# A change to a kernel

A Trainium2 kernel in Tile. Each change is traced through the code before it is run; then its result is given, and at the end why.

## The inputs

From the reference program:

~~~python
D_MODEL = 1024
BATCH = 1
SEQ = 256
DEPTH = 4
N_MIXERS = 3
ROPE_THETA = 500000.0
EPS = 1e-6
Q_BLOCK = 128
MASK_VALUE = -1e30
A_HEADS = 8
A_HEAD_DIM = D_MODEL // A_HEADS // 2
A_V_DIM = 2 * A_HEAD_DIM
A_ROT = A_HEAD_DIM // 4
B_HEADS = 16
B_Q_RANK = 384
B_KV_RANK = 256
B_NOPE = 64
B_ROPE = 32
B_V = 64
C_GROUPS = ((128, 1), (512, 4), (2048, 16))
C_HEADS = 16
C_HEAD_DIM = 64
C_ROT = C_HEAD_DIM // 4
C_BLOCK = 64
FFN_DIM = -(-8 * D_MODEL // (3 * 256)) * 256
N_A = (DEPTH + 2) // 3
N_B = (DEPTH + 1) // 3
N_C = DEPTH // 3
DEPTH_2 = 1
D_MIX = D_MODEL
D_SSM = D_MIX // 2
D_ATTN = D_MIX - D_SSM
SSM_GROUP = 16
N_SSM_GROUPS = D_SSM // SSM_GROUP
SSM_STATE = 64
DT_MIN = 1e-3
DT_MAX = 1e-1
HEAD_DIM = 64
N_HEADS = D_ATTN // HEAD_DIM
MOBA_BLOCK = 256
MOBA_TOPK = 3
Q_CHUNK = 16
D_FF = -(-8 * D_MODEL // (3 * 256)) * 256
RMS_EPS = 1e-6
_first_inputs = second_inputs
_narrow_inputs = second_inputs
_drawn_inputs = setup_inputs
def setup_inputs(seed=0):
    out = dict(first_inputs(seed))
    for name, value in second_inputs(seed + 1).items():
        if name != "x":
            out[name + "_2"] = value
    return out
def setup_inputs(seed=0):
    import zlib
    import numpy as np
    out = dict(_drawn_inputs(seed))
    spreads = {}
    factors = {'b_q_norm': 6.503}
    for name, (base, spread) in spreads.items():
        noise = np.random.default_rng([zlib.crc32(name.encode()), seed]).standard_normal(out[name].shape)
        drawn = base * np.exp(spread * noise) if base else spread * noise
        out[name] = jnp.asarray(drawn.astype(out[name].dtype))
    for name, factor in factors.items():
        out[name] = (out[name] * factor).astype(out[name].dtype)
    return out
~~~

## The kernel

This version passes the check below. Parts that the changes do not touch are left out, as marked.

~~~python
import math
from contextlib import ExitStack
import numpy as np
import concourse.bass as bass
from concourse import mybir
F32 = mybir.dt.float32
F32R = mybir.dt.float32r
AF = mybir.ActivationFunctionType
ALU = mybir.AluOpType
AX = mybir.AxisListType
S = 256
D = 1024
NT = 2
KC = 8
FFN = 2816
EPS = 1e-6
THETA = 500000.0
NEG = -1e30
CONST = {}
def _consts():
    cols = []
    def put(name, a):
        a = np.ascontiguousarray(a, np.float32).reshape(128, -1)
        CONST[name] = (sum(c.shape[1] for c in cols), a.shape[1])
        cols.append(a)
# ... lines 26 to 29 left out
    def rope(rot):
        inv = np.float32(THETA) ** (-np.arange(0, rot, 2, dtype=np.float32) / np.float32(rot))
        ang = np.arange(S, dtype=np.float32)[:, None] * inv.astype(np.float32)[None, :]
        return np.cos(ang), np.sin(ang)
    c, s = rope(16)
    for i, tk in enumerate(toks):
        put(f"cos{i}", np.concatenate([c, c], 1)[tk].reshape(NT, 128, 16).transpose(1, 0, 2))
        put(f"sin{i}", np.concatenate([-s, s], 1)[tk].reshape(NT, 128, 16).transpose(1, 0, 2))
# ... lines 38 to 49 left out
CONSTS = _consts()
def tile_kernel(ctx, tc, I, out, upto=99):
    nc = tc.nc
    V, A, T, G = nc.vector, nc.scalar, nc.tensor, nc.gpsimd
    ids = [0]
    def nm(s):
        ids[0] += 1
        return f"{s}_{ids[0]}"
    PS = bass.MemoryType.PSUM
    cp = ctx.enter_context(tc.tile_pool(name="cp", bufs=1))
    wr = ctx.enter_context(tc.tile_pool(name="wr", bufs=4))
    wh = ctx.enter_context(tc.tile_pool(name="wh", bufs=6))
    bp = ctx.enter_context(tc.tile_pool(name="bp", bufs=9))
    wk = ctx.enter_context(tc.tile_pool(name="wk", bufs=2))
    sp = ctx.enter_context(tc.tile_pool(name="sp", bufs=3))
    pp = ctx.enter_context(tc.tile_pool(name="pp", bufs=8, space=PS))
    dp = ctx.enter_context(tc.tile_pool(name="dp", bufs=2, space=bass.MemoryType.DRAM))
    BANKS = {"acc": 4, "E": 2, "T": 2}
    def psum(tag):
        return pp.tile([128, 512], F32, tag=tag, name=nm("ps" + tag), bufs=BANKS[tag])
    def big(shape, dt=F32):
        return bp.tile(shape, dt, tag="big", name=nm("big"))
    def work(shape, tag, dt=F32):
        n = int(np.prod(shape[1:]))
        tg, b = ("w05", 4) if n <= 128 else ("w1", 3) if n <= 256 else ("w2", 8) if n <= 512 else ("w4", 3)
        if tag == "aT":
            tg = "aT"
        return wk.tile(shape, dt, tag=tg, name=nm(tag), bufs=b)
    def small(w, tag="sm", bufs=None):
        kw = {} if bufs is None else {"bufs": bufs}
        return sp.tile([128, w], F32, tag=tag, name=nm(tag), **kw)
    def cs(t):
        return slice(t * 128, (t + 1) * 128)
    ncon = CONST["band"][0]
    con = cp.tile([128, ncon], F32, tag="con", name="con")
    x = cp.tile([128, NT, D], F32, tag="x", name="x")
    mhalf = cp.tile([128, 8], F32, tag="mhalf", name="mhalf")
    V.memset(mhalf, -0.5)
    gcol = cp.tile([128, 88], F32, tag="gcol", name="gcol")
    GAINS = {"attn_norm": 0, "ffn_norm": 32, "g_pre_ffn_2": 64, "g_pre_mix_2": 72, "final_norm": 80}
    xin = I["x"].rearrange("b (t p) d -> p (b t) d", p=128)
    def load_x(t, h):
        hs = slice(512 * h, 512 * h + 512)
        nc.sync.dma_start(x[:, t, hs], xin[:, t, hs])
    def load_gains(names):
        lo = GAINS[names[0]]
        rows = work([128, 128], "grow")
        n = 0
        for name in names:
            src = I[name].rearrange("(c p) -> c p", p=128) if name == "final_norm" else I[name].rearrange("l (c p) -> (l c) p", p=128)
            nc.sync.dma_start(rows[n:n + src.shape[0]], src)
            n += src.shape[0]
        pt = psum("T")
        T.transpose(pt[:, 0:n], rows[0:n], ident[0:n, 0:n])
        V.tensor_copy(gcol[:, lo:lo + n], pt[:, 0:n])
    def gains(name, i=0):
        return gcol[:, GAINS[name] + 8 * i:GAINS[name] + 8 * i + 8]
    def const(name, shape=None):
        o, w = CONST[name]
        return con[:, o:o + w]
    ident = const("ident")
    rope_t = [(const(f"cos{i}").rearrange("p (t r) -> p t r", t=NT), const(f"sin{i}").rearrange("p (t r) -> p t r", t=NT))
              for i in range(3)]
    rope_b = (const("cosb").rearrange("p (t r) -> p t r", t=NT), const("sinb").rearrange("p (t r) -> p t r", t=NT))
    def row(ap, width):
        g = work([128, width], "gb")
        nc.sync.dma_start(g, ap.partition_broadcast(128))
        return g
    def wload(src, kc, n):
        raw = wr.tile([128, kc, n], F32, tag="raw", name=nm("raw"))
        nc.sync.dma_start(raw, src.rearrange("(c p) n -> p c n", p=128))
        hi = wh.tile([128, kc, n], F32R, tag="hi", name=nm("hi"))
        lo = wh.tile([128, kc, n], F32R, tag="lo", name=nm("lo"))
        A.activation(hi, raw, AF.Copy)
        V.tensor_tensor(lo, raw, hi.bitcast(F32), op=ALU.subtract)
        return hi, lo
    waiting = []
    def pump(n=1):
        for _ in range(min(n, len(waiting))):
            waiting.pop(0)()
    def drain():
        pump(len(waiting))
    def mm3(o, xT, t, k0, unit, n, first, last):
        hi, lo = unit
        nk = hi.shape[1]
        for c in range(nk):
            a = xT[0][:, k0 + c, cs(t)]
            b = xT[1][:, k0 + c, cs(t)]
            T.matmul(o, a, hi[:, c, :n], start=(first and c == 0), stop=False)
            T.matmul(o, a, lo[:, c, :n], start=False, stop=False)
            T.matmul(o, b, hi[:, c, :n], start=False, stop=(last and c == nk - 1))
    def proj(xT, specs, consume, tmaj=False, kx=0, tags=(), mid=None):
        def units(spec):
            w, c0, n = spec
            nk = w.shape[0] // 128
            ku = 1024 // n if n <= 256 else 2
            for k in range(0, nk, ku):
                m = min(ku, nk - k)
                yield k, m, nk, w[k * 128:(k + m) * 128, c0:c0 + n], n
        if tmaj and len(specs) > 1 and sum(sp_[2] for sp_ in specs) > 512:
            proj(xT, specs[:1], consume, True, kx, tags[:1], mid)
            proj(xT, specs[1:], lambda i, t, p_: consume(i + 1, t, p_), False, kx, tags[1:])
        elif tmaj:
            us = []
            for sp_ in specs:
                us.append([])
                for k, m, nk, ap, n in units(sp_):
                    us[-1].append((k, nk, n, wload(ap, m, n)))
                    if mid and k == 0:
                        mid()
            for t in range(NT):
                for i, u in enumerate(us):
                    p_ = psum(tags[i][t] if i < len(tags) else "acc")
                    for k, nk, n, un in u:
                        mm3(p_[:, :n], xT, t, kx + k, un, n, k == 0, k + un[0].shape[1] == nk)
                        pump()
                    consume(i, t, p_[:, :n])
        else:
            for i, sp_ in enumerate(specs):
                p_ = [psum(tags[i][t] if i < len(tags) else "acc") for t in range(NT)]
                for k, m, nk, ap, n in units(sp_):
                    un = wload(ap, m, n)
                    for t in range(NT):
                        mm3(p_[t][:, :n], xT, t, kx + k, un, n, k == 0, k + m == nk)
                    pump()
                for t in range(NT):
                    consume(i, t, p_[t][:, :n])
    def outacc(acc, fT, lk, w, gk, nk, first, last, consume=None):
        us = []
        for k in range(0, nk, 2):
            m = min(2, nk - k)
            for n in range(2):
                un = wload(w[(gk + k) * 128:(gk + k + m) * 128, n * 512:(n + 1) * 512], m, 512)
                us.append((k, m, n, un))
                if not last:
                    for t in range(NT):
                        if acc[t][n] is None:
                            acc[t][n] = psum("acc")
                        mm3(acc[t][n], fT, t, lk + k, un, 512, first and k == 0, False)
                    pump()
        if last:
            for t in range(NT):
                for n in range(2):
                    if acc[t][n] is None:
                        acc[t][n] = psum("acc")
                    for k, m, nn, un in us:
                        if nn == n:
                            mm3(acc[t][n], fT, t, lk + k, un, 512, first and k == 0, k + m == nk)
                    consume(t, n, acc[t][n])
    class Chain:
        def __init__(self):
            self.last = None
        def __call__(self, *a, **kw):
            ins = T.matmul(*a, **kw)
            if self.last is not None:
                tc.add_manual_dep(ins.ins, self.last, mybir.DependencyInfo(mybir.DependencyClass.NoSync, mybir.DependencyReason.DATA),
                                  reason="bank order")
            self.last = ins.ins.name
    def newacc():
        return [[None, None] for _ in range(NT)]
    def rsq(o, ms, more=0.0):
        V.tensor_scalar(o, ms, more, EPS, op0=ALU.add, op1=ALU.add)
        G.tensor_tensor(o, o, mhalf[:, :o.shape[1]], op=ALU.pow)
    def split_out(dst, blocks, t, pt, scale=None):
        n = blocks.stop - blocks.start
        src = pt[:, :n * 128].rearrange("p (c q) -> p c q", c=n)
        hi, lo = dst[0][:, blocks, cs(t)], dst[1][:, blocks, cs(t)]
        if scale is None:
            A.activation(hi, src, AF.Copy)
            V.tensor_tensor(lo, src, hi.bitcast(F32), op=ALU.subtract)
        else:
            A.activation(hi, src, AF.Copy, scale=scale)
            V.scalar_tensor_tensor(lo, src, scale, hi.bitcast(F32), op0=ALU.mult, op1=ALU.subtract)
    def transp(pt, i, src):
        n = src.shape[1]
        T.transpose(pt[:n, i * 128:(i + 1) * 128], src, ident)
    def meansq(o, src, n):
        j = work([128, src.shape[1]], "junk")
        A.activation(j, src, AF.Square, scale=n ** -0.5, accum_out=o)
    def pair():
        return big([128, KC, S], F32R), big([128, KC, S], F32R)
    class Prep:
        def __init__(self, gain):
            self.hT = pair()
            self.r = small(NT, "r")
            self.ss = small(2 * NT, "ss")
            self.gain = gain
        def turn(self, t, h):
            pt = psum("acc")
            for i in range(4):
                transp(pt, i, x[:, t, 512 * h + 128 * i:512 * h + 128 * i + 128])
            c = slice(4 * h, 4 * h + 4)
            v4 = lambda z: z.rearrange("p (c q) -> p c q", c=4)
            xg = work([128, 512], "xg")
            V.tensor_tensor(v4(xg), v4(pt), self.gain[:, c].unsqueeze(2).to_broadcast([128, 4, 128]), op=ALU.mult)
            split_out(self.hT, c, t, xg)
        def half(self, t, h, late=0):
            hs = slice(512 * h, 512 * h + 512)
            self.turn(t, h)
            with tc.high_priority(-late):
                meansq(self.ss[:, 2 * t + h:2 * t + h + 1], x[:, t, hs], D)
                if h == 1:
                    rsq(self.r[:, t:t + 1], self.ss[:, 2 * t:2 * t + 1], self.ss[:, 2 * t + 1:2 * t + 2])
    def add_x(t, n, p_):
        xs = x[:, t, n * 512:(n + 1) * 512]
        V.tensor_tensor(xs, p_, xs, op=ALU.add)
    def add_to(nxt):
        def consume(t, n, p_):
            add_x(t, n, p_)
            nxt.half(t, n)
        return consume
    def ffn(P, gate, up, w_out, close, side=iter(())):
        hT, r = P.hT, P.r
        blocks = [(0, 256)] + [(256 + 512 * i, 512) for i in range(5)]
        acc = newacc()
        prev = None
        for bi, (c0, n) in enumerate(blocks):
            nk = n // 128
            sg = {}
            fT = (big([128, 4, S], F32R), big([128, 4, S], F32R))
            def cons(i, t, p_):
                if i == 0:
                    sg[t] = work([128, 512], "sg")
                    A.activation(sg[t][:, :n], p_, AF.Silu, scale=r[:, t:t + 1])
                else:
                    f = work([128, 512], "f")
                    V.scalar_tensor_tensor(f[:, :n], p_, r[:, t:t + 1], sg[t][:, :n], op0=ALU.mult, op1=ALU.mult)
                    def turn(fT=fT, nk=nk):
                        pt = psum("E")
                        for c in range(nk):
                            transp(pt, c, f[:, cs(c)])
                        split_out(fT, slice(0, nk), t, pt)
                    waiting.append(turn)
            proj(hT, [(gate[0], gate[1] + c0, n), (up[0], up[1] + c0, n)], cons, tmaj=(bi == 0), tags=("EE", "TT"))
            if prev is not None:
                outacc(acc, prev[0], 0, w_out, prev[1] // 128, prev[2], prev[1] == 0, False)
            prev = (fT, c0, nk)
            next(side, None)
            next(side, None)
        drain()
        nxt, consume = close()
        outacc(acc, prev[0], 0, w_out, prev[1] // 128, prev[2], False, True, consume)
        return nxt
    def rope(v, nh, r2, cos, sin, tag):
        a = work([128, nh, 2 * r2], tag + "a")
        b = work([128, nh, 2 * r2], tag + "b")
        bc = lambda u: u.unsqueeze(1).to_broadcast([128, nh, u.shape[1]])
        V.tensor_tensor(a, v, bc(cos), op=ALU.mult)
        V.tensor_tensor(b[:, :, 0:r2], v[:, :, r2:], bc(sin[:, 0:r2]), op=ALU.mult)
        V.tensor_tensor(b[:, :, r2:], v[:, :, 0:r2], bc(sin[:, r2:]), op=ALU.mult)
        V.tensor_tensor(v, a, b, op=ALU.add)
    def to_T2(dst, d0, src, n, t):
        def turn():
            pt = psum("T")
            for i in range(n):
                transp(pt, i, src[:, cs(i)])
            split_out(dst, slice(d0, d0 + n), t, pt)
        waiting.append(turn)
    def scores(outs, q, k, qs, ks):
        for i, (a, b) in enumerate(((0, 0), (1, 0), (0, 1))):
            for e, o in enumerate(outs):
                rows = slice(64 * e, 64 * e + 64)
                T.matmul(o, q[a][(rows,) + qs], k[b][(rows,) + ks], start=(i == 0), stop=(i == 2))
    def to_T(dst, d0, src, n, t, eng):
        def turn():
            pt = psum("T")
            for i in range(n):
                transp(pt, i, src[:, cs(i)])
            o = dst[:, d0:d0 + n, cs(t)]
            s_ = pt[:, :n * 128].rearrange("p (c q) -> p c q", c=n)
            if eng is A:
                A.activation(o, s_, AF.Copy)
            else:
                V.tensor_copy(o, s_)
        waiting.append(turn)
    def layer_a(P, i, j, close, mid=None):
        hT, r = P.hT, P.r
        li = 0.8 - 0.6 * math.exp(-0.3 * i)
        w = I["a_w_qkv"][j]
        vs = big([128, NT, D])
        qT, kT = pair(), pair()
        cos, sin = rope_t[0]
        wo = I["a_w_o"][j]
        sums, aTs = {}, {}
        def qk(hb):
            def consume(a, t, p_):
                dst = work([128, 512], "qs")
                A.activation(dst, p_, AF.Copy, scale=r[:, t:t + 1])
                rope(dst.rearrange("p (h d) -> p h d", d=64)[:, :, 0:16], 8, 8, cos[:, t], sin[:, t], "ra")
                to_T2((qT, kT)[a], 4 * hb, dst, 4, t)
            proj(hT, [(w, 512 * hb, 512), (w, 1024 + 512 * hb, 512)], consume, tmaj=(hb == 0),
                 tags=("EE",) if hb == 0 else (), mid=mid)
        def vproj(hb):
            def consume(a, t, p_):
                A.activation(vs[:, t, 512 * hb:512 * hb + 512], p_, AF.Copy, scale=r[:, t:t + 1])
            proj(hT, [(w, 2048 + 512 * hb, 512)], consume)
        def soft(hb):
            drain()
            for t in range(NT):
                s4 = sums[hb, t] = small(8, "s4")
                for dpi in range(2):
                    d0 = 4 * hb + 2 * dpi
                    E = [psum("E"), psum("E")]
                    st = small(12, "st")
                    p4 = work([128, 4, S], "p4")
                    for a in range(2):
                        scores([E[e][:, S * a:S * a + S] for e in range(2)], qT, kT, (d0 + a, cs(t)), (d0 + a, slice(0, S)))
                    for e in range(2):
                        heads(E[e], 2, S, 0.125, st[:, 2 * e:2 * e + 2], s4[:, 4 * e + 2 * dpi:4 * e + 2 * dpi + 2],
                              p4[:, 2 * e:2 * e + 2])
                    V.reciprocal(st[:, 4:6], s4[:, 4 + 2 * dpi:6 + 2 * dpi])
                    V.scalar_tensor_tensor(st[:, 6:8], s4[:, 2 * dpi:2 * dpi + 2], nlam, st[:, 4:6], op0=ALU.mult, op1=ALU.mult)
                    ap_ = work([128, 2, S], "ap")
                    for a in range(2):
                        V.scalar_tensor_tensor(ap_[:, a], p4[:, 2 + a], st[:, 6 + a:7 + a], p4[:, a], op0=ALU.mult, op1=ALU.add)
                    aTs[hb, t, dpi] = tr4([ap_[:, a, cs(c)] for a in range(2) for c in range(2)], A)
        def av(hb, oT):
            for t in range(NT):
                po, pm = psum("TE"[t]), Chain()
                s4 = sums[hb, t]
                for a in range(4):
                    for c in range(2):
                        pm(po[:, cs(a)], aTs[hb, t, a // 2][:, 2 * (a % 2) + c], vs[:, c, cs(4 * hb + a)], start=(c == 0), stop=(c == 1))
                sq = work([128, 512], "sq")
                A.activation(sq, po, AF.Square, scale=128 ** -0.5)
# ... lines 375 to 378 left out
                V.tensor_tensor(st[:, 0:4], st[:, 0:4], st[:, 4:8], op=ALU.mult)
                rsq(st[:, 8:12], st[:, 0:4])
                V.tensor_tensor(st[:, 12:16], st[:, 8:12], st[:, 4:8], op=ALU.mult)
                on = work([128, 512], "on")
                V.tensor_tensor(on.rearrange("p (a d) -> p a d", a=4), po.rearrange("p (a d) -> p a d", a=4),
                                st[:, 12:16].unsqueeze(2).to_broadcast([128, 4, 128]), op=ALU.mult)
                def turn(on=on, t=t):
                    pt = psum("T")
                    for a in range(4):
                        transp(pt, a, on[:, cs(a)])
                    split_out(oT, slice(4 * hb, 4 * hb + 4), t, pt, scale=sub)
                waiting.append(turn)
        qk(0)
        if i == 0:
            load_gains(["ffn_norm", "g_pre_ffn_2", "g_pre_mix_2", "final_norm"])
        lv = work([128, 256], "lamv")
        for q_, nme in enumerate(("a_lambda_q1", "a_lambda_k1", "a_lambda_q2", "a_lambda_k2")):
            nc.sync.dma_start(lv[:, 64 * q_:64 * q_ + 64], I[nme][j].partition_broadcast(128))
        lp = work([128, 128], "lamp")
        lv4 = lv.rearrange("p (a b d) -> p a b d", a=2, b=2)
# ... lines 399 to 405 left out
        sub = le[:, 3:4]
        nc.sync.dma_start(sub, I["a_subln"][j].rearrange("(p o) -> p o", o=1))
        V.tensor_scalar(sub, sub, 1.0 - li, None, op0=ALU.mult)
        soft(0)
# ... lines 410 to 416 left out
        av(1, oT)
        acc = newacc()
        outacc(acc, oT, 0, wo, 0, 4, True, False)
        drain()
        nxt, consume = close()
        outacc(acc, oT, 4, wo, 4, 4, False, True, consume)
        return nxt
    def tr4(blocks, eng, aT=None):
        pt = psum("T")
        for c, b in enumerate(blocks):
            transp(pt, c, b)
        if aT is None:
            aT = work([128, 4, 128], "aT")
        v = pt.rearrange("p (a q) -> p a q", a=4)
        if eng is A:
            A.activation(aT, v, AF.Copy)
        else:
            V.tensor_copy(aT, v)
        return aT
    def heads(E, n, k, scale, nmx, so, p, mask=None):
        src = E[:, :n * k].rearrange("p (a k) -> p a k", a=n)
        if mask is None:
            V.tensor_reduce(nmx, src, axis=AX.X, op=ALU.max)
        else:
            sm = work([128, n, k], "sm")
            for a in range(n):
                V.tensor_tensor_reduce(sm[:, a], src[:, a], mask, 1.0, -3e38, op0=ALU.add, op1=ALU.max,
                                       accum_out=nmx[:, a:a + 1])
            src = sm
        V.tensor_scalar(nmx, nmx, -scale, None, op0=ALU.mult)
        for a in range(n):
            A.activation(p[:, a], src[:, a], AF.Exp, bias=nmx[:, a:a + 1], scale=scale, accum_out=so[:, a:a + 1])
    def layer_b(P, i, j, close):
# ... lines 450 to 458 left out
        def consa(c, t, p_):
# ... lines 460 to 465 left out
            V.tensor_tensor(a_[:, cut], a_[:, cut], gb[:, cut], op=ALU.mult)
            def turn():
                pt = psum("T")
                for k in range(n // 128):
                    transp(pt, k, a_[:, cut.start + 128 * k:cut.start + 128 * k + 128])
                split_out(latT, slice(3, 5) if c else slice(0, 3), t, pt)
            waiting.append(turn)
            rsq(rl[:, m:m + 1], ss[:, m:m + 1])
            if c:
# ... lines 475 to 481 left out
        def qkv(hb):
            qkT = qkTs[hb] = big([128, 8, S])
            def consq(c, t, p_):
                qs = work([128, 4, 96], "qs")
                A.activation(qs.rearrange("p h d -> p (h d)"), p_, AF.Copy, scale=rl[:, t:t + 1])
                rope(qs[:, :, 64:96], 4, 16, cos[:, t], sin[:, t], "rb")
                def turn():
                    pt = psum("T")
                    for h in range(4):
                        transp(pt, h, qs[:, h])
                    V.tensor_copy(qkT[0:96, 0:4, cs(t)], pt[0:96].rearrange("p (h q) -> p h q", h=4))
                waiting.append(turn)
            def conskv(c, t, p_):
                ks = work([128, 4, 96], "ks")
# ... lines 496 to 498 left out
                A.activation(vs[:, t, 256 * hb:256 * hb + 256].rearrange("p (h d) -> p h d", h=4), pv[:, :, 64:128],
                             AF.Copy, scale=rl[:, 2 + t:3 + t])
                def turn():
                    pt = psum("T")
                    for h in range(4):
                        transp(pt, h, ks[:, h])
                    A.activation(qkT[0:96, 4:8, cs(t)], pt[0:96].rearrange("p (h q) -> p h q", h=4), AF.Copy)
                waiting.append(turn)
            proj(latT, [(wq, 384 * hb, 384)], consq)
            if hb == 0:
                drain()
            proj(latT, [(wkv, 512 * hb, 512)], conskv, kx=3)
        def soft(hb):
# ... lines 512 to 514 left out
            for t in range(NT):
                for hp in range(2):
                    E = psum("E")
# ... lines 518 to 527 left out
        def av(hb, oT):
            po, pm = psum("T"), Chain()
            for h in range(4):
                for c in range(NT):
                    pm(po[64 * (h % 2):64 * (h % 2) + 64, S * (h // 2):S * (h // 2) + S],
                       vs[:, c, 256 * hb + 64 * h:256 * hb + 64 * h + 64], aTs[hb][:, h, c], start=(c == 0), stop=(c == NT - 1))
            src = po.rearrange("p (b q) -> p b q", b=2)
            hi, lo = (z[:, 2 * hb:2 * hb + 2] for z in oT)
            A.activation(hi, src, AF.Copy)
            V.tensor_tensor(lo, src, hi.bitcast(F32), op=ALU.subtract)
# ... lines 538 to 547 left out
        av(3, oT)
        acc = newacc()
        outacc(acc, oT, 0, wo, 0, 6, True, False)
        drain()
        nxt, consume = close()
        outacc(acc, oT, 6, wo, 6, 2, False, True, consume)
        return nxt
    def layer_c(P, i, j, close):
        h0, r0 = P.hT, P.r
        band = work([128, NT, 192], "band")
        o_, w_ = CONST["band"]
        nc.sync.dma_start(band, I["consts"][:, o_:o_ + w_].rearrange("p (t k) -> p t k", t=NT))
        masks = [None, const("m1"), const("m2")]
        w, wo = I["c_w_qkv"][j], I["c_w_o"][j]
# ... lines 562 to 564 left out
        scr = {g: dp.tile([S, D], F32, tag=f"scr{g}", name=nm("scr"), bufs=1) for g in (1, 2)}
        rd = dp.tile([S, 1], F32, tag="rd", name="rd", bufs=1)
        G.dma_start(rd.rearrange("(t p) o -> p t o", p=128), r0.unsqueeze(2))
        def permuted(g):
# ... lines 569 to 571 left out
            for t in range(NT):
                G.dma_start(rs[g][:, t:t + 1], rd.rearrange("(i ph) o -> ph i o", ph=dil[g])[nph * t:nph * t + nph])
            for kh in range(2):
                ksl = slice(4 * kh, 4 * kh + 4)
                for a in range(2):
                    src = h0[a][:, ksl].bitcast(F32).rearrange("p k (i ph) -> p k ph i", ph=dil[g])
# ... lines 578 to 582 left out
        def step(g, hb):
# ... lines 584 to 588 left out
            vs = work([128, NT, 512], "vs")
            qkT = big([128, 8, S])
            first = g == 0 and hb == 0
            def consqk(a, t, p_):
                dst = work([128, 512], "qs")
                A.activation(dst, p_, AF.Copy, scale=r[:, t:t + 1])
                rope(dst.rearrange("p (h d) -> p h d", d=64)[:, :, 0:16], 8, 8, cos[:, t], sin[:, t], "ra")
                to_T(qkT, 4 * a, dst, 4, t, (A, V)[a])
            def consv(a, t, p_):
                A.activation(vs[:, t], p_, AF.Copy, scale=r[:, t:t + 1])
            c0 = 3072 * g + 512 * hb
            proj(hg, [(w, c0, 512), (w, c0 + 1024, 512)], consqk, tmaj=first, tags=("EE",) if first else ())
            yield
            drain()
            aTs = {}
            prs = ((0, 1, 2, 3),) if g else ((0, 1), (2, 3))
            nck, k = (1, 128) if g else (2, 192)
            for t in range(NT):
                k0 = 128 * t if g else 64 * t
                for pr in prs:
                    n = len(pr)
                    Es = [psum("E"), psum("E")]
                    for a, d in enumerate(pr):
                        for e in range(2):
                            T.matmul(Es[e][:, k * a:k * a + k], qkT[64 * e:64 * e + 64, d, cs(t)],
                                     qkT[64 * e:64 * e + 64, 4 + d, k0:k0 + k], start=True, stop=True)
                    for e, E in enumerate(Es):
                        p_ = work([128, n, 128 * nck], "p2")
                        if g == 0:
                            G.memset(p_[:, :, 192 - 192 * t:256 - 192 * t], 0.0)
                        st = small(8, "st")
                        heads(E, n, k, 0.125, st[:, 0:n], st[:, 4:4 + n], p_ if g else p_[:, :, k0:k0 + k], masks[g] if g else band[:, t])
                        hs_ = slice(8 * hb + 2 * pr[0] + e, 8 * hb + 2 * pr[-1] + e + 1, 2)
                        V.tensor_copy(stv[:, t, :, hs_], st.rearrange("p (a n) -> p a n", a=2)[:, :, 0:n])
                        aTs[t, e, pr] = tr4([p_[:, a, cs(c)] for a in range(n) for c in range(nck)], (A, V)[e])
            yield
            proj(hg, [(w, c0 + 2048, 512)], consv)
            hc = slice(512 * hb, 512 * hb + 512)
            for t in range(NT):
                po, pm = psum("T"), Chain()
                for e in range(2):
                    for pr in prs:
                        for a, d in enumerate(pr):
                            h = 2 * d + e
                            for c in range(nck):
                                pm(po[:, 64 * h:64 * h + 64], aTs[t, e, pr][:, nck * a + c],
                                   vs[:, t if g else c, 64 * h:64 * h + 64], start=(c == 0), stop=(c == nck - 1))
                if g:
# ... lines 637 to 646 left out
        def run(st, *then):
            next(st)
            for f in then:
                f()
            for _ in st:
                pass
        def spread(g):
            scs = dp.tile([S, 32], F32, tag="scs", name=nm("scs"))
            stats[g] = small(NT * 32, "stu", bufs=2)
            nph = dil[g] // 2
            for t in range(NT):
                G.dma_start(scs.rearrange("(i ph) c -> ph i c", ph=dil[g])[nph * t:nph * t + nph], stg[g][:, 32 * t:32 * t + 32])
            G.dma_start(stats[g].rearrange("p (t c) -> p t c", t=NT), scs.rearrange("(t p) c -> p t c", p=128))
        def dilated(t, hb):
            v1, v2, v12 = v4(stats[1]), v4(stats[2]), v4(st12)
            hc = slice(512 * hb, 512 * hb + 512)
            hh = slice(8 * hb, 8 * hb + 8)
            f = small(16, "f2")
            merge(v12[:, t, 0, hh], f[:, 0:8], f[:, 8:16], v12[:, t, 1, hh], v1[:, t, :, hh], v2[:, t, :, hh])
            wsum(og[2][:, t, hc], og[2][:, t, hc], f[:, 8:16], og[1][:, t, hc], f[:, 0:8])
        def total(t, hb, o0):
            hc = slice(512 * hb, 512 * hb + 512)
            hh = slice(8 * hb, 8 * hb + 8)
            f = small(32, "f")
            nM, w0, w1, dd = f[:, 0:8], f[:, 8:16], f[:, 16:24], f[:, 24:32]
# ... lines 672 to 693 left out
        last = step(0, 1)
# ... lines 695 to 700 left out
        for _ in last:
            pass
        acc = newacc()
# ... lines 704 to 708 left out
    def merge(nM, wa, wb, s, sa, sb):
        V.tensor_tensor(nM, sa[:, 0], sb[:, 0], op=ALU.min)
        V.tensor_tensor(wa, nM, sa[:, 0], op=ALU.subtract)
        V.tensor_tensor(wb, nM, sb[:, 0], op=ALU.subtract)
        A.activation(wa, wa, AF.Exp)
        A.activation(wb, wb, AF.Exp)
        n = wa.shape[1]
        tmp = small(16, "mg")[:, :n]
        V.tensor_tensor(tmp, wa, sa[:, 1], op=ALU.mult)
        V.tensor_tensor(s, wb, sb[:, 1], op=ALU.mult)
        V.tensor_tensor(s, s, tmp, op=ALU.add)
    def wsum(o, a, wa, b, wb):
        v = lambda z: z.rearrange("p (h d) -> p h d", d=64)
        n = wa.shape[1]
        bc = lambda z: z.unsqueeze(2).to_broadcast([128, n, 64])
        tmp = work([128, 512], "ws")
        V.tensor_tensor(v(tmp), v(b), bc(wb), op=ALU.mult)
        V.tensor_tensor(v(o), v(a), bc(wa), op=ALU.mult)
        V.tensor_tensor(o, o, tmp, op=ALU.add)
    class Late:
        def __getattr__(self, name):
            def op(*a, **kw):
                with tc.high_priority(-400):
                    return getattr(V, name)(*a, **kw)
            return op
    L = Late()
    def twork(shape, tag):
        n = int(np.prod(shape[1:]))
        return work(shape, tag) if n > 512 else wk.tile(shape, F32, tag="aT", name=nm(tag), bufs=8)
    def cmul(ore, oim, ar, ai, br, bi, shape, neg=False):
        ta, tb = twork(shape, "cm"), twork(shape, "cm")
        L.tensor_tensor(ore, ar, br, op=ALU.mult)
        L.tensor_tensor(ta, ai, bi, op=ALU.mult)
        L.tensor_tensor(ore, ore, ta, op=(ALU.add if neg else ALU.subtract))
        L.tensor_tensor(oim, ai, br, op=ALU.mult)
        L.tensor_tensor(tb, ar, bi, op=ALU.mult)
        L.tensor_tensor(oim, oim, tb, op=(ALU.subtract if neg else ALU.add))
    TAB = {}
    def ssm_tables():
        f3 = lambda n, tag: sp.tile([128, n], F32, tag=tag, name=nm(tag), bufs=1)
# ... lines 749 to 764 left out
        dr_ = sp.tile([4, 4, 2, 16], F32, tag="ssdr", name="ssdr", bufs=1)
# ... lines 766 to 842 left out
        wd = dp.tile([2, 128, 2048], F32, tag="wd", name="wd", bufs=1)
        vd = dp.tile([2, 128, 2048], F32, tag="vd", name="vd", bufs=1)
        kd = dp.tile([2, 16, 15 * 256], F32, tag="kd", name="kd", bufs=1)
        ed = dp.tile([3, 128, 512], F32, tag="ed", name="ed", bufs=1)
# ... lines 847 to 907 left out
        for _ in range(3):
# ... lines 909 to 920 left out
        def __init__(self, g1, c1, c2):
            g = small(8, "g12")
            V.tensor_tensor(g, c1, c2, op=ALU.mult)
            super().__init__(g)
            self.g1 = row(g1, D)
            self.st = small(8, "st2p")
        def half(self, t, h):
            hs = slice(512 * h, 512 * h + 512)
            xh = x[:, t, hs]
            self.turn(t, h)
            ss, st = self.ss, self.st[:, 4 * t:4 * t + 4]
            meansq(ss[:, 2 * t + h:2 * t + h + 1], xh, D)
            V.tensor_tensor(xh, xh, self.g1[:, hs], op=ALU.mult)
            meansq(st[:, h:h + 1], xh, D)
            if h == 1:
                r1, r2 = st[:, 2:3], st[:, 3:4]
                rsq(r1, ss[:, 2 * t:2 * t + 1], ss[:, 2 * t + 1:2 * t + 2])
                V.tensor_scalar(r2, st[:, 0:1], st[:, 1:2], r1, op0=ALU.add, op1=ALU.mult)
                V.tensor_scalar(r2, r2, r1, EPS, op0=ALU.mult, op1=ALU.add)
                G.tensor_tensor(r2, r2, mhalf[:, 0:1], op=ALU.pow)
                V.tensor_tensor(self.r[:, t:t + 1], r1, r2, op=ALU.mult)
                A.activation(x[:, t], x[:, t], AF.Copy, scale=r1)
# ... lines 943 to 947 left out
        rows = [work([128, 512], "sse") for _ in range(3)]
# ... lines 949 to 957 left out
    def mixer2(P, close):
# ... lines 959 to 962 left out
        qkT = big([128, 8, S])
        uc = work([128, 8, 128], "uc")
        tt = lambda o, a, b, op: V.tensor_tensor(o, a, b, op=op)
        def consu(c, t, p_):
            if c == 3:
                A.activation(vs[:, t], p_, AF.Copy, scale=r[:, t:t + 1])
                return
            dst = work([128, 512], "qs")
            A.activation(dst, p_, AF.Copy, scale=r[:, t:t + 1])
            if c == 0:
                for q_ in range(4):
                    (G if q_ == 3 else nc.sync).dma_start(uc[32 * q_ + 16 * t:32 * q_ + 16 * t + 16], dst[:, cs(q_)])
            else:
                to_T(qkT, 4 * (c - 1), dst, 4, t, (A, V)[c - 1])
# ... lines 977 to 983 left out
        for b in range(2):
            V.tensor_copy(uo[:, 4 * b:4 * b + 4], uv[:, 4 * b:4 * b + 4])
            def turn(b=b):
                pt = psum("T")
                for q_ in range(4):
                    transp(pt, q_, uo[:, 4 * b + q_].rearrange("p j h -> p (j h)"))
                V.tensor_copy(ut[:, 4 * b:4 * b + 4], pt.rearrange("p (g c) -> p g c", g=4))
            waiting.append(turn)
        def inflow(a):
            def f():
                ins[a] = psum("E")
                for pr in range(16):
                    for g in range(2):
                        T.matmul(ins[a][64 * g:64 * g + 64, 32 * pr:32 * pr + 32], wt[a][:, pr, g], utv[:, pr % 8, 2 * g + pr // 8],
                                 start=True, stop=True)
                if a:
                    with tc.high_priority(-100):
                        states()
            return f
# ... lines 1003 to 1024 left out
        o_, w_ = CONST["caus"]
        nc.sync.dma_start(caus, I["consts"][:, o_:o_ + w_].rearrange("p (t k) -> p t k", t=NT))
        proj(hT, [(w, 512, 512), (w, 1024, 512)], lambda c, t, p_: consu(1 + c, t, p_))
        yb = [psum("acc"), psum("acc")]
        yo = work([128, 8, 8, 16], "yo")
        ys = work([128, NT, 512], "ys")
        for b in range(2):
            ym = Chain()
            for g8 in range(4 * b, 4 * b + 4):
                for q_ in range(4):
                    g, pr = q_ // 2, (q_ % 2) * 8 + g8
                    o = yb[b][32 * q_:32 * q_ + 32, 128 * (g8 - 4 * b):128 * (g8 - 4 * b) + 128]
                    ym(o, utv[:, g8, q_], tt_[g].rearrange("p (i x y h) -> p x y i h", x=4, y=4, h=16)[:, pr % 4, pr // 4],
                       start=True, stop=False)
                    for a in range(2):
                        ym(o, xp[a][64 * g:64 * g + 64, pr, 0:32], vt[a][64 * g:64 * g + 64, pr], start=False, stop=(a == 1))
            yh = work([128, 8, 64], "yh")
            A.activation(yh.rearrange("p i (g h) -> p g i h", g=4), yb[b].rearrange("p (g i h) -> p g i h", g=4, i=8), AF.Copy, scale=0.5)
            ga = work([128, 8, 64], "ga")
            A.activation(ga, yh, AF.Square, scale=2.0)
            V.tensor_scalar(ga, ga, 0.044715, 1.0, op0=ALU.mult, op1=ALU.add)
            tt(ga, ga, yh, ALU.mult)
            A.activation(ga, ga, AF.Tanh, scale=2.0 * math.sqrt(2.0 / math.pi))
            V.scalar_tensor_tensor(yo[:, :, 4 * b:4 * b + 4].rearrange("p i g h -> p i (g h)"), ga, 1.0, yh, op0=ALU.add, op1=ALU.mult)
        for t in range(NT):
            for q_ in range(4):
                nc.sync.dma_start(ys[:, t, cs(q_)], yo[32 * q_ + 16 * t:32 * q_ + 16 * t + 16].rearrange("c i g h -> c i (g h)"))
        drain()
        aTs, sums = {}, {}
        prs = (((0, 1, 2, 3),), ((0, 1), (2, 3)))
        for t in range(NT):
            k = 128 * (t + 1)
            s8 = sums[t] = small(16, "s8")
            for pr in prs[t]:
                n = len(pr)
                Es = [psum("E"), psum("E")]
                for a, d in enumerate(pr):
                    for e in range(2):
                        T.matmul(Es[e][:, k * a:k * a + k], qkT[64 * e:64 * e + 64, d, cs(t)], qkT[64 * e:64 * e + 64, 4 + d, 0:k],
                                 start=True, stop=True)
                for e, E in enumerate(Es):
                    p_ = work([128, n, k], "p2")
                    st = small(4, "st")
                    heads(E, n, k, 0.125, st[:, 0:n], s8[:, 4 * e + pr[0]:4 * e + pr[0] + n], p_, caus[:, t, 0:k])
                    aTs[t, e, pr] = tr4([p_[:, a, cs(c)] for a in range(n) for c in range(t + 1)], (A, V)[e])
        proj(hT, [(w, 1536, 512)], lambda c, t, p_: consu(3, t, p_))
        mT = pair()
        rows = [row(I[n_][0], 512) for n_ in ("g_attn_out_2", "b_glu_2", "g_ssm_out_2")]
        G.tensor_scalar(rows[2], rows[2], 0.5, None, op0=ALU.mult)
        def normed(src, half, grow, t, blocks):
            st = small(2, "stn")
            j = work([128, 512], "junk")
            A.activation(j, src, AF.Square, scale=half * 512 ** -0.5, accum_out=st[:, 0:1])
            rsq(st[:, 1:2], st[:, 0:1])
            o = work([128, 512], "nrm")
            V.scalar_tensor_tensor(o, src, st[:, 1:2], grow, op0=ALU.mult, op1=ALU.mult)
            def turn():
                pt = psum("T")
                for c in range(4):
                    transp(pt, c, o[:, cs(c)])
                split_out(mT, blocks, t, pt)
            waiting.append(turn)
        yT = (big([128, 4, S], F32R), big([128, 4, S], F32R))
        for t in range(NT):
            pt = psum("T")
            for c in range(4):
                transp(pt, c, ys[:, t, cs(c)])
            split_out(yT, slice(0, 4), t, pt)
        def consg(c, t, p_):
            z = work([128, 512], "zg")
            tt(z, p_, rows[1], ALU.add)
            A.activation(z, z, AF.Tanh, scale=0.5)
            V.scalar_tensor_tensor(ys[:, t], z, 1.0, ys[:, t], op0=ALU.add, op1=ALU.mult)
            normed(ys[:, t], 0.5, rows[2], t, slice(0, 4))
        proj(yT, [(I["w_glu_2"][0], 0, 512)], consg, tmaj=True, tags=("EE",))
        for t in range(NT):
            po, pm = psum("TE"[t]), Chain()
            s8 = sums[t]
            for e in range(2):
                for pr in prs[t]:
                    for a, d in enumerate(pr):
                        h = 2 * d + e
                        for c in range(t + 1):
                            pm(po[:, 64 * h:64 * h + 64], aTs[t, e, pr][:, (t + 1) * a + c], vs[:, c, 64 * h:64 * h + 64],
                               start=(c == 0), stop=(c == t))
            pump()
# ... lines 1111 to 1113 left out
            for e in range(2):
                V.tensor_tensor(d4(ya)[:, :, e], d4(po)[:, :, e], s8[:, 8 + 4 * e:12 + 4 * e].unsqueeze(2).to_broadcast([128, 4, 64]),
                                op=ALU.mult)
            normed(ya, 1.0, rows[0], t, slice(4, 8))
        wo = I["w_out_2"][0]
        acc = newacc()
        outacc(acc, mT, 0, wo, 0, 4, True, False)
        drain()
        nxt, consume = close()
        outacc(acc, mT, 4, wo, 4, 4, False, True, consume)
        return nxt
    def post(gain, then):
        gb = row(gain, D)
        held = {}
        def consume(t, n, p_):
            if n == 0:
                held["ss"] = small(4, "stp")
            st = held["ss"]
            meansq(st[:, n:n + 1], p_, D)
            held[n] = work([128, 512], "pst")
            V.tensor_tensor(held[n], p_, gb[:, 512 * n:512 * n + 512], op=ALU.mult)
            if n == 1:
                rsq(st[:, 3:4], st[:, 0:1], st[:, 1:2])
                for m in range(2):
                    xs = x[:, t, 512 * m:512 * m + 512]
                    V.scalar_tensor_tensor(xs, held[m], st[:, 3:4], xs, op0=ALU.mult, op1=ALU.add)
                    then(t, m)
        return consume
    o_ = out.rearrange("b (t p) d -> p (b t) d", p=128)
    def store(t, n):
        hs = slice(512 * n, 512 * n + 512)
        nc.sync.dma_start(o_[:, t, hs], x[:, t, hs])
    class Stop:
        half = staticmethod(store)
    def ffn1(P, i, close, side=iter(())):
        gu = I["f_w_gu"][i]
        return ffn(P, (gu, 0), (gu, FFN), I["f_w_out"][i], close, side)
    def closer(k, gain):
        def close():
            nxt = Stop if k == upto else gain()
            return nxt, add_to(nxt)
        return close
    def attn(i):
        return lambda: Prep(gains("attn_norm", i))
    def ffnn(i):
        return lambda: Prep(gains("ffn_norm", i))
    nc.sync.dma_start(con[:, 0:128], I["consts"][:, 0:128])
    load_x(0, 0)
    load_gains(["attn_norm"])
    P = attn(0)()
    load_x(0, 1)
    for h in range(2):
        P.half(0, h, 60)
    def second():
        for h in range(2):
            load_x(1, h)
            P0.half(1, h, 60)
        nc.sync.dma_start(con[:, 128:], I["consts"][:, 128:ncon])
    P0 = P
    side = ssm_tables()
    def part():
        for p in side:
            if p:
                return
            yield
    def mix2():
        for _ in side:
            pass
        nxt = Prep2(I["final_norm"], gains("final_norm"), gains("g_pre_mix_2"))
        get_tables()
        return nxt
    def ffn2():
        nxt = Stop if upto == 9 else Prep(gains("g_pre_ffn_2"))
        return nxt, post(I["g_post_mix_2"][0], nxt.half)
# ... lines 1188 to 1200 left out
    for layer in layers[:upto]:
        P = layer(P)
_INS = [
    "x", "attn_norm", "ffn_norm", "final_norm", "a_w_qkv", "a_lambda_q1", "a_lambda_k1", "a_lambda_q2", "a_lambda_k2",
    "a_subln", "a_w_o", "b_w_a", "b_q_norm", "b_kv_norm", "b_w_qb", "b_w_kvb", "b_w_o", "c_w_qkv", "c_w_o", "f_w_gu",
    "f_w_out", "g_pre_mix_2", "w_in_2", "ssm_a_re_2", "ssm_a_im_2", "ssm_log_dt_2", "ssm_b_re_2", "ssm_b_im_2",
# ... lines 1207 to 1209 left out
def kernel(**inputs):
    import concourse.bacc as bacc
    import concourse.tile as tile
    from concourse.bass_utils import run_bass_kernel_spmd
    nc = bacc.Bacc("TRN2", target_bir_lowering=False, num_devices=1)
    arrays = {"consts": CONSTS}
    arrays.update((n, np.ascontiguousarray(inputs[n])) for n in _INS)
    aps = {n: nc.dram_tensor(f"in_{n}", a.shape, mybir.dt.from_np(a.dtype), kind="ExternalInput").ap() for n, a in arrays.items()}
    out = nc.dram_tensor("out", (1, S, D), F32, kind="ExternalOutput").ap()
# ... lines 1219 to 1223 left out
~~~

## The check

Each version is built for the chip and then run in the instruction-level simulator with its race detector on. The run must end, and the outputs must be finite and agree with the reference within bounds. A version can fail by a data race, a semaphore race, a deadlock, NaN or inf, wrong values, a read of memory that it has not written, or a refusal by the build. The simulator fills memory that was never written with NaN and refuses most reads of bytes that still belong to an earlier tile. Tile gives a tile its slot at its first write; tiles of one tag take their slots in the order in which the code first writes them, while other ready work may be reordered; a deadlock over slots is found when the kernel is built.

## Change 1, to the kernel above

~~~diff
--- before.py
+++ after.py
@@ -138,6 +138,16 @@
             T.matmul(o, a, hi[:, c, :n], start=(first and c == 0), stop=False)
             T.matmul(o, a, lo[:, c, :n], start=False, stop=False)
             T.matmul(o, b, hi[:, c, :n], start=False, stop=(last and c == nk - 1))
+    def mm3r(jobs):
+        nk = jobs[0][4][0].shape[1]
+        for c in range(nk):
+            for turn in range(2):
+                for i, (z, w) in enumerate(((0, 0), (0, 1), (1, 0))):
+                    for g in range(2):
+                        o, xT, t, k0, unit, n, first, last = jobs[g ^ turn]
+                        r = slice(64 * g, 64 * g + 64)
+                        T.matmul(o, xT[z][r, k0 + c, cs(t)], unit[w][r, c, :n], start=(first and c == 0 and turn == 0 and i == 0),
+                                 stop=(last and c == nk - 1 and turn == 1 and i == 2))
     def proj(xT, specs, consume, tmaj=False, kx=0, tags=(), mid=None):
         def units(spec):
             w, c0, n = spec
@@ -169,8 +179,7 @@
                 p_ = [psum(tags[i][t] if i < len(tags) else "acc") for t in range(NT)]
                 for k, m, nk, ap, n in units(sp_):
                     un = wload(ap, m, n)
-                    for t in range(NT):
-                        mm3(p_[t][:, :n], xT, t, kx + k, un, n, k == 0, k + m == nk)
+                    mm3r([(p_[t][:, :n], xT, t, kx + k, un, n, k == 0, k + m == nk) for t in range(NT)])
                     pump()
                 for t in range(NT):
                     consume(i, t, p_[t][:, :n])
@@ -185,7 +194,7 @@
                     for t in range(NT):
                         if acc[t][n] is None:
                             acc[t][n] = psum("acc")
-                        mm3(acc[t][n], fT, t, lk + k, un, 512, first and k == 0, False)
+                    mm3r([(acc[t][n], fT, t, lk + k, un, 512, first and k == 0, False) for t in range(NT)])
                     pump()
         if last:
             for t in range(NT):
~~~

### Trace

1. The hunks in order.
 - Hunk 1 adds `mm3r(jobs)`: per K-chunk `c`, per `turn` and per product `i`, it issues two matmuls with K = 64, for `g` = 0 and 1. Operands are `xT[z][r, k0 + c, cs(t)]` and `unit[w][r, c, :n]` with `r = slice(64 * g, 64 * g + 64)`. The output is the PSUM tile of `jobs[g ^ turn]`.
 - Hunk 2, in the non-`tmaj` branch of `proj`, replaces two `mm3` calls (t = 0, 1) by one `mm3r` on `p_[0]` and `p_[1]`, from tags "acc", "E" or "T".
 - Hunk 3, in the non-last branch of `outacc`, does the same on `acc[0][n]` and `acc[1][n]` of tag "acc".
 No semaphore, pool, tag or tile size changes.

2. Arithmetic of `mm3r`. Call job 0's bank A and job 1's bank B.
 - Turn 0: g=0 sends rows 0-63 to A; g=1 sends rows 64-127 to B.
 - Turn 1: `g ^ turn` swaps, so g=0 sends rows 0-63 to B and g=1 sends rows 64-127 to A.
 - The pairs (z, w) are (0,0), (0,1), (1,0): hi·hi, hi·lo, lo·hi, the same three as `mm3`.
 Each bank gets 3 products × 2 halves per chunk, which sum to the full K = 128 contraction. The t in each job selects `cs(t)` together with its own output, so no token tile is swapped. The sums are complete.

3. Flags. `start=(first and c == 0 and turn == 0 and i == 0)` is true once for A (g=0) and once for B (g=1), each being its bank's first matmul. The output covers partitions 0-127, so the clear reaches all four quadrants of its own bank only. Every later matmul on the bank has start False and the same columns `:n`, hence adds. Is `stop` right? It is set at turn 1, i = 2, of the last chunk, for g=0 (B) and g=1 (A), the final write of each. In `outacc`, `last` is False, and the later `mm3` with `first` False carries on the sum. Flags close.

4. Indices. In `proj`, n = 512 gives ku = 2 and nk = 2 per unit; n = 256 gives ku = 4; n = 384 gives ku = 2. First trip c = 0 reads chunk kx+k, last trip c = nk-1 reads kx+k+m-1, as in `mm3`. `jobs[0][4][0].shape[1]` is the hi tile's chunk count, shared by both jobs because both pass the same `un`. For `ffn`'s first block, `outacc` has nk = 2 and one group; for the others nk = 4, two groups with lk + k = 0 and 2. No bounds problem, and the bytes read were written by the same producers as before on all 128 partitions.

5. Legality. The lhsT and rhs both start at partition 0 or 64 with 64 rows, in F32R, matching row tile positions 0 and 64. `scores` in the same kernel already issues F32R matmuls on rows `64 * e` of a `pair()`. Output is one bank, at most 512 fp32 columns. Nothing for the build to refuse is visible here.

6. Allocation order in `outacc`. Before, acc[0][n] was allocated and written before acc[1][n] was allocated. Now the loop allocates acc[0][n] and then, still before any write, acc[1][n]. The list is built as `for t in range(NT)` only after both exist, so no None is passed. First writes are A (g=0) then B (g=1), the allocation order. At most four "acc" tiles are live, equal to `BANKS["acc"]` = 4, unchanged. Could a slot deadlock arise? In `proj`, both `p_` were already held until their `consume` calls, so the slot demand is the same. Closed.

7. Two row tiles at work. Is the concurrent pair g=0, g=1 safe? Within one (turn, i), the pair writes A and B, two different PSUM tiles and so two banks. That satisfies the requirement of separate banks.

8. The turn boundary. Issue order for c = 0, with r0 for rows 0-63 and r1 for rows 64-127:
 - turn 0: r0→A, r1→B, r0→A, r1→B, r0→A, r1→B
 - turn 1: r0→B, r1→A, r0→B, r1→A, r0→B, r1→A
 The sixth and seventh are adjacent: r1→B and then r0→B. They are in different row tiles and write the same bank, all four quadrants, the same columns. What orders them? They are both TensorE instructions, so Tile adds queue order only. The Trainium skill (TensorE) states that matmuls in distinct row groups run concurrently, starting about 4 ns apart. The fifth matmul, r0→A, was issued just before the sixth, so r0 becomes free slightly before r1 finishes its stream to B. The seventh can then enter B while the sixth is still writing there. FIFO start and finish order does not keep the streams apart.

9. The chunk boundary. Turn 1 of c ends r0→B, r1→A; turn 0 of c = 1 starts r0→A. Again r1→A is followed directly by r0→A. Middle trips (c = 1, 2) would repeat it in a four-chunk unit, and so does each change from one unit to the next when no other matmul lies between. With nk = 2 there are three such crossings per call.

10. Does a rule cover it? The Trainium skill (PSUM) says different row tiles cannot access the same PSUM bank at the same time, that software must synchronise them, and that such writes raise a collision or silently give wrong sums. Tile's bank tracking leaves exactly this pair to the author: queue order is not enough across row tiles, and each row tile should have its own PSUM tile. `mm3r` makes both row tiles write each of A and B.

11. Comparison with printed row-tiled matmuls. `scores` writes `outs[e]` from rows `64 * e`, so each bank belongs to one row tile. `step` and the attention of `mixer2` use `Es[e]` likewise. In `mixer2`, `ym` does put rows 64g into one bank for both g. There, each group begins with a full-K `ym(o, utv[:, g8, q_], ...)`, which occupies all row groups, so an r0 write and an r1 write always have a full-array matmul between them. `mm3r` has no such matmul at its boundaries, so this difference is real.

12. Other engines. Reads of the banks remain in `consume` after the last matmul, with waits from Tile on the producing instructions. The final matmuls are r0→B then r1→A; Tile's dependency covers every writer of the tile through queue order on the TensorE, whose matmuls complete in program order by the Trainium skill (TensorE). No new cross-engine exposure is found. The parts of `layer_a`, `qkv` and others that are left out do not alter `mm3r`.

13. Weighing. Values, flags, indices, slots and operand legality come out clean. The one fault is the unsynchronised same-bank write by two row tiles, at every turn and chunk boundary, from the first non-`tmaj` projection on. It needs no unusual schedule, as the two matmuls are neighbours in the queue. What stays uncertain is whether the check reports so short an overlap. The forecast is a PSUM bank conflict between row tiles, reported as a race.

Verdict before the run: it fails with a data race (chance of passing: 27 in 100).

### Result

The version failed with a data race.

~~~text
PsumBankConflict: PSUM bank conflict (core 0): PE WRITE(psacc_46_249) and the earlier PE WRITE(psacc_46_249) both use PSUM bank 5, partitions 0-31, and nothing orders them: the earlier instruction is PE instruction #75 and engine PE is only synchronized with PE instructions through #50. PSUM collision: two Tensor Engine matmuls from different row tiles (stationary operands at SBUF partitions 64 and 0, tiling mode 64x128) write the same PSUM bank quadrant (partitions 0-127 and 0-127) without ordering. The PE array runs different row tiles of one tiling mode concurrently; on trn2 this is NRT error 1004 (PSUM_COLLISION) at 4 or more fp32 columns per matmul and silently wrong sums at 1-2 columns.
Prior Instruction I-261 :  PE Matmult out=[dt.float32@psacc_46_249_set:[[512, 128], [1, 512]]] in=[dt.float32r@hi_48_252_set+65536:[[1024, 64], [1, 512]], dt.float32r@big_4_91_set+131200:[[2048, 64], [1, 128]]] start_tensor_calc=False stop_tensor_calc=False tile_size=(64, 128) tile_position=(64, 0) 
Current Instruction I-262 :  PE Matmult out=[dt.float32@psacc_46_249_set:[[512, 128], [1, 512]]] in=[dt.float32r@hi_48_252_set:[[1024, 64], [1, 512]], dt.float32r@big_3_90_set+128:[[2048, 64], [1, 128]]] start_tensor_calc=False stop_tensor_calc=False tile_size=(64, 128) tile_position=(0, 0) 
~~~

## Trying a fix

Steps 8 to 10 found it: instruction #75, I-261, is turn 0's last `r1→B` (`big_4` and `hi_48` at partition 64); I-262 is turn 1's first `r0→B`. Both write `psacc_46_249`, bank 5. Every swap needs a wait or an explicit drain before its bank changes row tile.

~~~diff
--- before.py
+++ after.py
@@ -86,4 +86,5 @@
     mhalf = cp.tile([128, 8], F32, tag="mhalf", name="mhalf")
     V.memset(mhalf, -0.5)
+    fence = cp.tile([128, 2], F32, tag="fence", name="fence")
     gcol = cp.tile([128, 88], F32, tag="gcol", name="gcol")
     GAINS = {"attn_norm": 0, "ffn_norm": 32, "g_pre_ffn_2": 64, "g_pre_mix_2": 72, "final_norm": 80}
@@ -141,6 +142,9 @@
     def mm3r(jobs):
         nk = jobs[0][4][0].shape[1]
-        for c in range(nk):
-            for turn in range(2):
+        for turn in range(2):
+            if turn or not jobs[0][6]:
+                for g in range(2):
+                    V.tensor_copy(fence[:, g:g + 1], jobs[g][0][:, 0:1])
+            for c in range(nk):
                 for i, (z, w) in enumerate(((0, 0), (0, 1), (1, 0))):
                     for g in range(2):
~~~

Each bank keeps one row tile through a turn. Before every swap, also between units, VectorE reads the bank after its last write, and the next matmul overwrites the column read, so TensorE must wait. All 6 * nk products and both flags remain. The new tile is 128 by 2 and adds no PSUM. The main risk is that the simulator refuses reading a partial sum before `stop`; a smaller one is SBUF room for `fence`. Chance of passing: 78 in 100.

The patched version stopped with an error in the simulator.

~~~text
RuntimeError: Attempt to read from psum tensor psacc_45_249 but that data is in the middle of an accumulation group. 
~~~

### A second try, on top of the first

The first try's cause stands; the race is not reported, though the run stopped early. The patch fell short: its `V.tensor_copy(fence[:, g:g + 1], jobs[g][0][:, 0:1])` reads bank A, `psacc_45_249`, after turn 0, when `start` has opened the group and `stop` waits for turn 1, and the simulator refuses that read. The order must come without touching PSUM. Rewriting column 0 of the unit's `hi` in place supplies it: VectorE must wait for the matmuls that read `hi`, and later readers wait for VectorE. So the last product before a swap and the first after it must read `hi` in both banks. A new unit has a fresh `hi`, which links nothing across units; each unit must therefore begin and end with r0 on A and r1 on B.

~~~diff
--- before.py
+++ after.py
@@ -86,5 +86,4 @@
     mhalf = cp.tile([128, 8], F32, tag="mhalf", name="mhalf")
     V.memset(mhalf, -0.5)
-    fence = cp.tile([128, 2], F32, tag="fence", name="fence")
     gcol = cp.tile([128, 88], F32, tag="gcol", name="gcol")
     GAINS = {"attn_norm": 0, "ffn_norm": 32, "g_pre_ffn_2": 64, "g_pre_mix_2": 72, "final_norm": 80}
@@ -142,15 +141,16 @@
     def mm3r(jobs):
         nk = jobs[0][4][0].shape[1]
-        for turn in range(2):
-            if turn or not jobs[0][6]:
-                for g in range(2):
-                    V.tensor_copy(fence[:, g:g + 1], jobs[g][0][:, 0:1])
+        steps = ((0, ((0, 0),)), (1, ((0, 0), (0, 1), (1, 0))), (0, ((1, 0), (0, 1))))
+        for s_, (turn, prods) in enumerate(steps):
+            if s_:
+                edge = jobs[0][4][0][:, :, 0:1]
+                V.tensor_copy(edge, edge.bitcast(F32))
             for c in range(nk):
-                for i, (z, w) in enumerate(((0, 0), (0, 1), (1, 0))):
+                for i, (z, w) in enumerate(prods):
                     for g in range(2):
                         o, xT, t, k0, unit, n, first, last = jobs[g ^ turn]
                         r = slice(64 * g, 64 * g + 64)
-                        T.matmul(o, xT[z][r, k0 + c, cs(t)], unit[w][r, c, :n], start=(first and c == 0 and turn == 0 and i == 0),
-                                 stop=(last and c == nk - 1 and turn == 1 and i == 2))
+                        T.matmul(o, xT[z][r, k0 + c, cs(t)], unit[w][r, c, :n], start=(first and c == 0 and s_ == 0),
+                                 stop=(last and c == nk - 1 and s_ == 2 and i == 1))
     def proj(xT, specs, consume, tmaj=False, kx=0, tags=(), mid=None):
         def units(spec):
~~~

Steps carry 1, 3 and 2 products per chunk: per bank 3 on each half, as before. Both swaps have a `hi` product on either side, so VectorE's wait and TensorE's wait separate the row tiles; units join on the same row tile. No PSUM is read early, and `hi` keeps its already rounded values. What remains open is whether full-array `mm3` beside row-tiled matmuls in `outacc` is accepted, as `ym` suggests, and slot order under two more VectorE copies per unit. Chance of passing: 77 in 100.

The patched version passed the check.

The pass confirms both swaps inside a unit and full-height `mm3` beside row-tiled writes, in the simulator but not on a chip. The patch cures the fault and keeps the row tiles; it gives up overlap across two swaps per unit. "each unit must therefore begin and end" is too strong: a unit need only start in the orientation its banks last had, so alternating turns would do. "The order must come without touching PSUM" rests only on the simulator's refusal of the first try's read: hardware allows a synchronised read of a partial sum inside an open accumulation group. In the first try the matmul after the read would also add to the column, not overwrite it; as a write it would still have to wait. No other printed place needs mending.

## Why change 1 failed

The rule in step 10 decides it: different row tiles may not write one bank at the same time, and software must order them. Tile gives two TensorE instructions queue order only. Before the change, `mm3` protected these lines: each matmul has K = 128 and occupies the whole array height. A chip would be harmed: the message gives error 1004 at 4 or more fp32 columns, and these matmuls write up to 512.

The trace in hindsight. Step 8 decided it, and step 10 supplies the rule.

Step 9 is partly false: "so does each change from one unit to the next". This can hold in `proj`, but in `outacc` `for n in range(2)` is the inner loop, so adjacent units write `acc[..][0]` and `acc[..][1]`, which are different banks. Its three crossings per two-chunk call recount correctly: turn, chunk, turn.

Step 11 is right that a full-height `ym(o, utv[:, g8, q_], ...)` stands between the two row tiles, but `mixer2` has a further protection: `o` covers partitions from `32 * q_` and `g = q_ // 2`, so each bank quadrant receives only one of the two row tiles. Its pass therefore does not show that a full-height matmul alone orders two row tiles in one quadrant.

The first result settles step 13's doubt whether so short an overlap is reported. The first try's refusal came from its own read of an open accumulation group; the runs showed no second fault in the change. The patched version takes its order from the weights tile instead.

To carry over. When a matmul is split into row tiles on TensorE, list the consecutive writes to each PSUM bank across every loop boundary. Two different row tiles of one tiling mode writing one bank quadrant need more than queue order, even if each simultaneous pair uses separate banks.
